# A change to a kernel

A Trainium2 kernel in raw Bass. Each change is traced through the code before it is run; then its result is given, and at the end why.

## The inputs

From the reference program:

~~~python
D_MODEL = 1024
BATCH = 1
SEQ = 1024
DEPTH = 2
CTX_LEN = 256
GRID_W = 64
SWA_HEADS = 4
SWA_KV_HEADS = 2
SWA_HEAD_DIM = 64
SWA_WINDOW = 128
SWA_BLOCK = 128
DN_HEADS = 4
DN_HEAD_DIM = 64
DN_CONV = 5
DN_CHUNK = 64
RET_HEADS = 4
RET_QK_DIM = 32
RET_V_DIM = 64
RET_CHUNK = 64
MLA_HEADS = 4
MLA_Q_RANK = 256
MLA_KV_RANK = 128
MLA_NOPE_DIM = 64
MLA_ROPE_DIM = 32
MLA_V_DIM = 64
MLA_BLOCK = 128
D_FF = 4 * D_MODEL
ROPE_BASE = 10000.0
NORM_EPS = 1e-6
LN_EPS = 1e-5
DEEPNORM_ALPHA = (2 * DEPTH) ** 0.25
DEEPNORM_BETA = (8 * DEPTH) ** -0.25
SWA_Q = SWA_HEADS * SWA_HEAD_DIM
SWA_KV = SWA_KV_HEADS * SWA_HEAD_DIM
DN_W = DN_HEADS * DN_HEAD_DIM
RET_QK = RET_HEADS * RET_QK_DIM
RET_V = RET_HEADS * RET_V_DIM
MLA_OUT = MLA_HEADS * MLA_V_DIM
MIX_WIDTH = SWA_Q + DN_W + RET_V + MLA_OUT
IN_SPLITS = (SWA_Q, SWA_KV, SWA_KV, 3 * DN_W, DN_W, 4 * DN_HEADS, RET_QK, RET_QK, RET_V, RET_V,
             MLA_Q_RANK, MLA_KV_RANK, MLA_ROPE_DIM)
IN_WIDTH = sum(IN_SPLITS)
~~~

The reference program's inputs, by name, type and shape:

~~~text
x: float32 [1, 1024, 1024]
c: float32 [1, 1024]
ctx: float32 [1, 256, 1024]
c_ctx: float32 [1024]
ada_w: float32 [2, 1024, 6144]
ada_b: float32 [2, 6144]
w_in: float32 [2, 1024, 2736]
swa_sink: float32 [2, 4]
dn_conv_w: float32 [2, 5, 768]
dn_a_log: float32 [2, 2, 4]
dn_dt_bias: float32 [2, 2, 4]
dn_norm_g: float32 [2, 64]
ret_log1m_gamma: float32 [2, 2, 4]
ret_norm_g: float32 [2, 256]
mla_q_norm: float32 [2, 256]
mla_w_uq: float32 [2, 256, 384]
mla_kv_norm: float32 [2, 128]
mla_w_ukv: float32 [2, 128, 512]
w_out: float32 [2, 1024, 1024]
ln1_g: float32 [2, 1024]
ln1_b: float32 [2, 1024]
w_ff1: float32 [2, 1024, 4096]
w_ff2: float32 [2, 4096, 1024]
ln2_g: float32 [2, 1024]
ln2_b: float32 [2, 1024]
~~~

## The kernel

This version passes the check below. Parts that the changes do not touch are left out, as marked.

~~~python
from contextlib import ExitStack, contextmanager
import numpy as np
import concourse.bass as bass
from concourse import mybir
ALU = mybir.AluOpType
ACT = mybir.ActivationFunctionType
AX = mybir.AxisListType
F32 = mybir.dt.float32
F32R = mybir.dt.float32r
P = 128
DM = 1024
KT = DM // P
NCTX, NLAT = 256, 1024
NTOK = NCTX + NLAT
NT = NTOK // P
CT = NCTX // P
DEPTH = 2
GRID_W = 64
H = 4
# ... lines 20 to 22 left out
HALF = KT * CW // 2
ALPHA = float((2 * DEPTH) ** 0.25)
# ... lines 25 to 32 stand in the diff
for calls in ADA_WITH:
    STREAM += ([] if STREAM else 4 * ["ada"]) + 2 * ["half"] + 2 * len(calls) * ["ada"] + (PREP_HALVES - 2 + OUT_HALVES) * ["half"]
ADA_AT = [n for n, kind in enumerate(STREAM) if kind == "ada"][::2]
HALF_AT = [n for n, kind in enumerate(STREAM) if kind == "half"]
# ... lines 37 to 42 left out
def chunk_params():
    at, out = 0, {}
# ... lines 45 to 66 left out
def constants():
# ... lines 68 to 70 left out
    out = {
# ... lines 72 to 78 left out
        "heads_diag": (a // 32) == (np.arange(256)[None, :] // 64),
        "pick": (i[:, None] % 32) == np.arange(2)[None, :],
        "rope": rope_tables(),
    }
    return {k: np.ascontiguousarray(v, dtype=f).reshape(P, -1) for k, v in out.items()}
# ... lines 84 to 100 stand in the diff
    for j in range(4):
        for h in range(2):
            gather[ch // 64 == h, j, 2 * j + h] = 64.0 if j < 2 else 1.0
            widen[ch % 32 == 2 * j + h, j, 64 * h:64 * h + 64] = 1.0
    eps = np.where(ch % 32 < 4, 4 * 64 * EPS, 4 * EPS).astype(f)
    return np.concatenate([gather.reshape(P, -1), widen.reshape(P, -1), eps[:, None]], 1)
def spread(ap, axis, n):
    shape = list(ap.shape)
    shape.insert(axis, n)
    return ap.unsqueeze(axis).broadcast_to(shape)
class Lane:
    def __init__(self, eng, name, sems, book):
        self.e, self.name, self.sems, self.book = eng, name, sems, book
        self.seen, self.at = {}, {}
        self.i, self.times, self.loops, self.n, self.base, self.phase = None, 1, 0, 0, 0, 0
    def nth(self, name, k=1, per=0):
        v = self.seen.get(name, 0) + k
        return v + self.i * per if per and self.i is not None else v
    def passed(self, name, n):
        self.seen[name] = self.seen.get(name, 0) + n
    def tally(self, name, n=1):
        key = (self.phase, name)
        self.book["new"][key] = self.book["new"].get(key, 0) + n * self.times
        return n
    def link(self, ins):
        self.n += 1
        ins.then_inc(self.sems["chain_" + self.name], 1)
        v = self.base + self.n
        if self.i is not None:
            v = v + self.i * self.book["links"].get((self.name, self.loops), 1)
        self.e.wait_ge(self.sems["chain_" + self.name], v)
    @contextmanager
    def loop(self, count, signals=(), down_from=None):
        self.base, self.n, self.times = self.base + self.n, 0, count
        if down_from is not None:
            tile = self.e.alloc_register(f"down_{self.name}_{self.loops}")
# ... lines 137 to 158 left out
        self.seen = dict(self.at)
SEM_NAMES = [
# ... lines 161 to 168 left out
    "r_kz", "r_kv", "r_state", "r_stage", "r_o",
    "g_tanh", "g_veps", "g_rstd", "g_y",
# ... lines 171 to 178 stand in the diff
        sb = lambda name, shape: ctx.enter_context(nc.sbuf_tensor(name, shape, F32))
        ps = ctx.enter_context(nc.psum_tensor("ps", [P, 8, 512], F32))
        sems = {n: ctx.enter_context(nc.semaphore(n)) for n in SEM_NAMES}
        cshape = {"ident": 128, "tri": 256, "upto": 256, "ones": 128, "rel": 256, "age": 256,
                  "left": 2, "heads_diag": 256, "pick": 2, "rope": NT * 128}
        consts = sb("consts", [P, sum(cshape.values())])
        cst, at = {}, 0
        for n_, w_ in cshape.items():
            cst[n_] = consts[:, at:at + w_]
            at += w_
        ident, ones = cst["ident"], cst["ones"]
        two = lambda n_: cst[n_].rearrange("p (a b) -> p a b", a=2)
        tri, upto, rel, age = (two(n_) for n_ in ("tri", "upto", "rel", "age"))
# ... lines 192 to 200 left out
        with ExitStack() as once:
            Xn, Hn, Yn, ring, temp = (once.enter_context(nc.sbuf_tensor(n, s_, F32)) for n, s_ in shapes.items())
        Xn_r, Hn_r, Yn_r, ring_r, temp_r = (ctx.enter_context(nc.sbuf_tensor(n + "_parts", s_, F32R)) for n, s_ in shapes.items())
# ... lines 204 to 208 left out
        def cut(region, base, *shape):
            n = int(np.prod(shape))
            ap = region[:, base:base + n]
            if len(shape) == 2:
                ap = ap.rearrange("p (a b) -> p a b", a=shape[0])
            if len(shape) == 3:
                ap = ap.rearrange("p (a b c) -> p a b c", a=shape[0], b=shape[1])
            return ap, base + n
# ... lines 217 to 246 left out
        m_k, b0 = cut(Yn, 0, H, NTOK)
        m_v, b1 = cut(Yn, b0, NT, 256)
# ... lines 249 to 257 left out
        for _ in range(3):
# ... lines 259 to 282 left out
        r_qs, _ = cut(temp, 0, 2, 2, P)
# ... lines 284 to 290 left out
        PADDED = NTOK + 8
        raw, i0 = cut(temp, 0, 6, PADDED)
        d_z, i1 = cut(temp, i0, NT, 256)
        d_ab, i2 = cut(temp, i1, NT, 16)
# ... lines 295 to 301 stand in the diff
        g_exp, gap = cut(Hn, gap, 3, P)
        d_bt, j6 = cut(Hn, j1 + PADDED - 4, NT, 8)
        d_x, j7 = cut(Hn, j6, NT, 8)
        d_w, j8 = cut(Hn, j7, NT, 8)
        norm_segments = [(320 * s_, 320 * s_ + 320) for s_ in range(4)]
        cv_y, _ = cut(Yn, 2 * NTOK, PADDED - 4)
        ringf = ring[:].rearrange("p a b -> p (a b)")
# ... lines 309 to 311 left out
        n_widen, l2 = cut(ringf, l2, 4, P)
        n_eps, l3 = cut(ringf, l2, 1)
        n_root, l4 = cut(ringf, l3, 320)
        assert l4 <= 2 * KT * CW
        sc, y0, r0_ = [], 2 * NTOK, 0
# ... lines 317 to 324 stand in the diff
                    half_, r0_ = cut(ringf, r0_, H, P)
                    b[n_].append(half_)
            for n_ in ("keg", "kt", "wt", "vn"):
# ... lines 328 to 334 left out
        H_hi, _ = cut(temp_r, 0, KT, NTOK)
        H_lo, _ = cut(Hn_r, 0, KT, NTOK)
        G_hi, _ = cut(Xn_r, 0, KT, NTOK)
        Y_lo, _ = cut(Yn_r, 0, KT, NTOK)
# ... lines 339 to 342 left out
        half = [ring[:, s, 0:HALF] for s in range(2)]
        half_lo = [ring_r[:, s, 0:HALF] for s in range(2)]
        half_hi = [ring_r[:, s, HALF:2 * HALF] for s in range(2)]
        ln_r, _ = cut(temp, 2048, 3, 512)
        squares, _ = cut(temp, 0, KT, NTOK)
# ... lines 348 to 437 left out
        def latent_users(L):
            units = latent_units(L)
            chunks, first = latent_chunks(units)
            at_, users = latent_ada(L), []
# ... lines 442 to 447 left out
        def gate_col(q, t):
            return 16 * q + t
        def gate_exp(kind, q, t):
            return g_exp[:, kind, :].rearrange("p (h n) -> p h n", h=H)[:, :, gate_col(q, t)]
        scan_tiles = [(s_, CT - 1 - s_) for s_ in range(CT)] + [(CT + s_, NT - 1 - s_) for s_ in range(NT - CT)]
        def scan_banks(s_, q):
            return (4, 5) if (s_, q) == (0, 1) else (6, 7)
        def scan_plan():
# ... lines 456 to 478 stand in the diff
                lane.e.sem_inc(sems[n_], k_)
        def x_saved(n_):
# ... lines 481 to 550 left out
                            sp.dma_start(d["kept"][:, ks, lo - NCTX:hi - NCTX], X[:, ks, lo:hi]).then_inc(sems[f"x_part_{2 * c + b}"], 16)
# ... lines 552 to 559 left out
                    sp.dma_start(X[:, :, NCTX:NTOK], d["kept"]).then_inc(sems["x_back"], 16)
# ... lines 561 to 583 left out
        def _(pe):
# ... lines 585 to 606 left out
                m.then_inc(sems["prod"], tally("prod"))
# ... lines 608 to 618 left out
                m.then_inc(sems["prod"], tally("prod"))
# ... lines 620 to 964 left out
            def dn_scan():
                blocks = [slice(0, 64), slice(64, P)]
                for what, s_, q, lv in scan_plan():
                    b, now, tile = sc[q], s_ % 2, scan_tiles[s_][q]
                    at_, inv, cols = b["at"][now], b["inv"][now], slice(tile * P, (tile + 1) * P)
# ... lines 970 to 980 stand in the diff
                                rows, at_row = blocks[g], 32 * (2 * g + e) + gate_col(q, tile)
                                m = pe.matmul(ps[:, bank, e * P:(e + 1) * P], ident[rows, at_row:at_row + 1].broadcast_to([64, P]), g_row[rows, q, :],
# ... lines 983 to 1053 stand in the diff
                        m.then_inc(sems[f"u_wmm{q}"], tally(f"u_wmm{q}"))
                    if what == "v":
                        pe.wait_ge(sems[f"u_wsb{q}"], nth(f"u_wsb{q}", s_ + 1))
# ... lines 1057 to 1065 left out
                        m.then_inc(sems[f"u_vmm{q}"], tally(f"u_vmm{q}"))
                    if what == "o":
                        pe.wait_ge(sems[f"u_vsb{q}"], nth(f"u_vsb{q}", s_ + 1))
                        pe.wait_ge(sems[f"u_kt{q}"], nth(f"u_kt{q}", s_ + 1))
# ... lines 1070 to 1148 left out
                            product(4 + n_ % 4, w, j, (U_hi, U_lo), FW // P, lo, hi).then_inc(sems["prod"], tally("prod"))
# ... lines 1150 to 1159 left out
                    product(n_ % 4, up_weights(s), j, (H_hi, H_lo), KT, *cols[c], hooks.get(n_, {})).then_inc(sems["prod"], tally("prod"))
# ... lines 1161 to 1175 left out
                                product(n_ % 4, up_weights(s), j, (H_hi, H_lo), KT, lo, hi).then_inc(sems["prod"], tally("prod"))
# ... lines 1177 to 1187 left out
                            product(n_ % 4, up_weights(s), j, (H_hi, H_lo), KT, lo, hi).then_inc(sems["prod"], tally("prod"))
# ... lines 1189 to 1207 left out
                    product(4 + n_ % 4, w, j % 4, (U_hi, U_lo), FW // P, lo, hi, hooks.get((j, lo, hi), {})).then_inc(sems["prod"], tally("prod"))
# ... lines 1209 to 1254 left out
        def _(act):
# ... lines 1256 to 1260 left out
            def flat(ap):
                return ap.rearrange("p a b -> p (a b)")
# ... lines 1263 to 1475 left out
                            act.wait_ge(sems["prod"], nth("prod", n_ + 1 - 2))
# ... lines 1477 to 1492 left out
            def dn_norm():
# ... lines 1494 to 1513 left out
                A(n_root, ps[:, 0, 0:320], ACT.Sqrt, bias=n_eps, scale=1.0).then_inc(sems["d_root"], tally("d_root"))
# ... lines 1515 to 1517 left out
                A(flat(d_w), flat(d_w), ACT.Ln).then_inc(sems["dn_gates2"], tally("dn_gates2"))
# ... lines 1519 to 1521 left out
                A(flat(g_row), ps[:, 5, 2 * P:4 * P], ACT.Copy)
                A(g_exp[:, 2, :], ps[:, 5, P:2 * P], ACT.Exp)
# ... lines 1524 to 1559 stand in the diff
            def gate(g_, L):
                lo, hi = tokens(L)[0]
                sq = flat(g_["sq"])
# ... lines 1563 to 1565 left out
                A(flat(g_["th"]), flat(g_["z"]), ACT.Tanh, scale=0.5).then_inc(sems["g_tanh"], tally("g_tanh"))
# ... lines 1567 to 1570 left out
                for c in range(NT // 2):
# ... lines 1572 to 1578 left out
                    A(Y[:, g_["rows"]:g_["rows"] + 2, 2 * c * P:2 * (c + 1) * P], ps[:, 5 + c % 2, :].rearrange("p (a b) -> p a b", a=2), ACT.Copy,
                      scale=g_["gain"]).then_inc(sems["yT_sb"], tally("yT_sb"))
# ... lines 1581 to 1589 left out
                    act.wait_ge(sems["prod"], nth("prod", 2 * len(cols) * (i + 1)))
# ... lines 1591 to 1626 left out
                    act.wait_ge(sems["prod"], nth("prod", n_ + 1, per and all_))
# ... lines 1628 to 1729 left out
                act.dma_start(Hn[:, j0:j1], d["levels"]).then_inc(sems["masks_in"], 16)
# ... lines 1731 to 1742 left out
        def _(dve):
# ... lines 1744 to 1748 left out
            def flat(ap):
                return ap.rearrange("p a b -> p (a b)")
# ... lines 1751 to 2020 left out
                            dve.wait_ge(sems["prod"], nth("prod", n_ + 1 - 2))
# ... lines 2022 to 2038 left out
            def dn_norm():
# ... lines 2040 to 2073 left out
                TT(g_exp[:, 1, :], ps[:, 5, P:2 * P], flat(g_tok), ALU.subtract).then_inc(sems["dn_gate_sb"], tally("dn_gate_sb"))
            def dn_scan():
                hd = lambda ap: ap.rearrange("p (h c) -> p h c", h=H)
                grams = [ps[:, n_:n_ + 2, :].rearrange("p e (a j c) -> p e a j c", a=2, j=2) for n_ in (4, 6)]
                by_half = lambda ap: ap.rearrange("p (j e) c -> p e j c", e=2)
# ... lines 2079 to 2110 stand in the diff
                        dve.wait_ge(sems[f"u_omm{q}"], nth(f"u_omm{q}", s_ + 1))
                        dve.wait_ge(sems[f"u_kept{q}"], nth(f"u_kept{q}", s_ + 1))
# ... lines 2113 to 2121 stand in the diff
                    n_ = NT * H // 2
                    dve.wait_ge(sems["sq_done"], nth("sq_done", c + 1))
# ... lines 2124 to 2219 left out
                    dve.wait_ge(sems["prod"], nth("prod", n_ + 1))
# ... lines 2221 to 2253 left out
                    dve.wait_ge(sems["prod"], nth("prod", up + n_ + 1))
# ... lines 2255 to 2265 left out
                        dve.wait_ge(sems["prod"], nth("prod", up + n_ + 1, up + down))
# ... lines 2267 to 2292 left out
                    dve.wait_ge(sems["prod"], nth("prod", up + n_ + 1))
# ... lines 2294 to 2354 left out
        def _(pool):
# ... lines 2356 to 2396 left out
            def retention():
# ... lines 2398 to 2404 left out
                for s_ in range(NT + 1):
                    if s_ < NT:
                        if s_ >= 2:
                            pool.wait_ge(sems["pv"], nth("pv", s_ - 1))
                        TT(r_qs[:, s_ % 2, :, :], spread(r_qkT[:, 0, tile_cols(ret_order[s_])], 1, 2), r_xi, ALU.mult).then_inc(sems["r_stage"], tally("r_stage"))
                    if s_:
                        of = slice(4 * ((s_ - 1) % 2), 4 * ((s_ - 1) % 2) + 4)
                        pool.wait_ge(sems["ss"], nth("ss", s_))
                        link(TS(rs[:, of], ss[:, of], 1.0 / 64, EPS, ALU.mult, ALU.add))
                        TT(rs2[:, of], rs[:, of], mhalf[:, 0:4], ALU.pow).then_inc(sems["rstd"], tally("rstd"))
# ... lines 2415 to 2418 left out
            def swa_attention(L):
                units, chunks, first, plan = swa_plan(L)
                for what, n_, ci in plan:
                    if what == "soft":
                        t, j = units[n_]
                        n_k = len(swa_keys(t)[0])
# ... lines 2425 to 2458 stand in the diff
                        TT(hd(b["keg"]), hd(kv_tok[:, tile, 0:256]), spread(gate_exp(0, q, tile), 2, 64), ALU.mult).then_inc(sems[f"u_keg{q}"], tally(f"u_keg{q}"))
                    if what == "kt":
# ... lines 2461 to 2466 stand in the diff
                    link(TT(by(half_hi[s]), by(half[s]), spread(ones, 1, HALF // P), ALU.mult))
                    TT(half_lo[s], half[s], half_hi[s].bitcast(F32), ALU.subtract).then_inc(sems["split"], tally("split"))
# ... lines 2469 to 2550 left out
    rows = lambda a: np.broadcast_to(np.ravel(a)[None, :], (P, np.size(a)))
# ... lines 2552 to 2590 left out
        d["kept"] = nc.dram_tensor("kept_x", (P, KT, NLAT), F32, kind="Internal").ap()
# ... lines 2592 to 2601 left out
~~~

## The check

Each version is built for the chip and then run in the instruction-level simulator with its race detector on. The run must end, and the outputs must be finite and agree with the reference within bounds. A version can fail by a data race, a semaphore race, a deadlock, NaN or inf, wrong values, a read of memory that it has not written, or a refusal by the build. The simulator fills memory that was never written with NaN and refuses most reads of bytes that still belong to an earlier tile.

## Change 1, to the kernel above

~~~diff
--- before.py
+++ after.py
@@ -25,8 +25,8 @@
 LN_EPS, EPS = 1e-5, 1e-6
 MIX_EPS = LN_EPS / ALPHA ** 2
 NEG = -1e30
-LEVELS = 7
-SCAN_MASKS = 7
+LEVELS = 5
+SCAN_MASKS = LEVELS + 1
 ADA_WITH = [[(0, 2), (0, 3), (0, 4), (0, 5), (1, 0), (1, 1)], [(1, 2), (1, 3), (1, 4), (1, 5)]]
 PREP_HALVES, OUT_HALVES = 11, 4
 STREAM = []
@@ -84,17 +84,19 @@
 def level_masks():
     i = np.arange(P)
     c, s = i[:, None], i[None, :]
-    out = np.zeros((P, 2, SCAN_MASKS, 64), np.float32)
+    out = np.zeros((P, 2, SCAN_MASKS, 32), np.float32)
     def packed(full):
-        return np.concatenate([full[0:64, 0:64], full[64:P, 64:P]], 0)
-    for lv in range(LEVELS - 1):
+        return np.concatenate([full[a:a + 32, a:a + 32] for a in range(0, P, 32)], 0)
+    for lv in range(LEVELS):
         same = (c >> (lv + 1)) == (s >> (lv + 1))
         lower = -1.0 * (same & (((c >> lv) & 1) == 1) & (((s >> lv) & 1) == 0))
         upper = -1.0 * (same & (((c >> lv) & 1) == 0) & (((s >> lv) & 1) == 1))
         for q in range(2):
             out[:, q, lv] = packed((lower, upper)[1 - q if lv == 0 else q])
-    out[:, :, LEVELS - 1] = packed(c == s)[:, None, :]
-    return out.reshape(P, -1)
+    out[:, :, LEVELS] = packed(c == s)[:, None, :]
+    in_pair = (i[:, None] // 32) % 2 == np.arange(64)[None, :] // 32
+    in_four = i[:, None] // 32 == np.arange(P)[None, :] // 32
+    return np.concatenate([out.reshape(P, -1), in_pair, in_four], 1).astype(np.float32)
 def norm_selectors():
     ch, r, f = np.arange(P), np.arange(32), np.float32
     gather, widen = np.zeros((P, 4, 32), f), np.zeros((P, 4, P), f)
@@ -171,8 +173,8 @@
     "c_y", "sel_in", "d_wide", "dn_ready", "d_sq", "d_sum", "d_root", "d_norm", "dn_gates",
     "dn_gates2", "dn_gate_mm", "dn_gate_sb", "r_ready", "sk",
 ] + [f"{n}{d}" for d in range(2) for n in (
-    "u_g", "u_arg", "u_dt", "u_gram", "u_first", "u_ymm", "u_ysb", "u_umm", "u_lower", "u_upper", "u_xmm", "u_xsb",
-    "u_zmm", "u_full", "u_keg", "u_wmm", "u_wsb", "u_vmm", "u_vsb", "u_omm", "u_done", "u_at", "u_kt", "u_kept")]
+    "u_g", "u_decay", "u_staged", "u_gram", "u_kq", "u_ymm", "u_ysb", "u_umm", "u_lower", "u_upper",
+    "u_wide", "u_far", "u_lmm", "u_inv", "u_acc", "u_keg", "u_wmm", "u_wsb", "u_vmm", "u_vsb", "u_omm", "u_done", "u_kt", "u_kept")]
 CREDITS = {"pe": {}, "dve": {}, "act": {}, "pool": {}}
 def build(nc, d, book):
     with ExitStack() as ctx:
@@ -295,7 +297,9 @@
         assert i1 == AB_AT and i2 <= 10448
         d_o = temp[:, 4 * PADDED:4 * PADDED + NT * 256].rearrange("p (t c) -> p t c", t=NT)
         kv_tok, j0 = cut(Hn, 0, NT, 512)
-        levels, j1 = cut(Hn, j0, 2, SCAN_MASKS, 64)
+        levels, j1 = cut(Hn, j0, 2, SCAN_MASKS, 32)
+        in_pair, j1 = cut(Hn, j1, 2, 32)
+        in_four, j1 = cut(Hn, j1, 4, 32)
         d_lg, gap = cut(Hn, j1, H, 32)
         g_row, gap = cut(Hn, gap, 2, P)
         g_tok, gap = cut(Hn, gap, H, 32)
@@ -317,8 +321,11 @@
         spare = j8
         for q_ in range(2):
             b = {}
-            for n_ in ("lower", "upper", "step", "first"):
-                b[n_], r0_ = cut(ringf, r0_, H, 64)
+            for n_ in ("lower", "upper", "first"):
+                b[n_], r0_ = cut(ringf, r0_, H, 32)
+            b["step"], _ = cut(ringf, r0_, H, 32)
+            b["far"], r0_ = cut(ringf, r0_, H, 64)
+            b["half"], r0_ = cut(ringf, r0_, H, 64)
             for n_ in ("at", "qkd", "inv"):
                 b[n_] = []
                 for _ in range(2):
@@ -456,23 +463,34 @@
             both = lambda what, s_, lv=0: [(what, s_, 0, lv), (what, s_, 1, lv)]
             one = lambda what, s_, q: [(what, s_, q, 0)]
             plan = []
-            for what in ("gsum", "arg", "exp", "gram", "at", "first"):
+            for what in ("gsum", "arg", "exp", "mask", "gram", "at", "qkd", "first"):
                 plan += both(what, 0)
-            plan += one("gsum", 1, 0) + both("seed", 0)
+            for what in ("gsum", "arg", "exp", "mask"):
+                plan += one(what, 1, 0)
+            plan += both("seed", 0)
             for s_ in range(NT):
                 late = lambda what, q: one(what, s_ - 1, q) if s_ else []
                 soon = lambda what, q: one(what, s_ + 1, q) if s_ + 1 < NT else []
                 then = lambda what, q: one(what, s_ + 2, q) if s_ + 2 < NT else []
                 y, u = (lambda lv, w_=w_: both(w_, s_, lv) for w_ in "yu")
-                plan += late("w", 0) + y(1) + late("w", 1) + late("kept", 0) + late("kept", 1) + soon("arg", 0)
-                plan += late("v", 0) + soon("exp", 0) + u(1) + y(2) + late("o", 0) + both("keg", s_) + soon("gram", 0)
-                plan += u(2) + late("out", 0) + soon("at", 0) + late("v", 1) + y(3) + soon("gsum", 1)
-                plan += u(3) + soon("first", 0) + soon("arg", 1) + y(4) + soon("exp", 1) + late("o", 1) + soon("gram", 1)
-                plan += u(4) + late("out", 1) + soon("at", 1) + y(5) + soon("first", 1) + u(5) + both("kt", s_)
-                plan += then("gsum", 0) + soon("seed", 0) + [("x", s_, 0, 0)] + soon("seed", 1) + [("z", s_, 0, 0)]
-            for what in ("w", "kept", "v", "o", "out"):
+                plan += late("w", 0) + y(1) + late("w", 1) + late("kept", 0) + late("kept", 1)
+                plan += u(1) + late("v", 0) + soon("gram", 0) + soon("at", 0)
+                plan += y(2) + late("v", 1) + late("o", 0)
+                plan += u(2) + late("out", 0) + late("o", 1) + soon("qkd", 0) + soon("first", 0)
+                plan += y(3) + soon("gsum", 1) + late("out", 1)
+                plan += u(3) + soon("arg", 1) + soon("exp", 1) + soon("mask", 1) + late("acc", 0)
+                plan += y(4) + soon("gram", 1) + both("keg", s_)
+                plan += u(4) + [("a", s_, 0, 0)] + soon("at", 1) + late("acc", 1)
+                plan += [("b", s_, 0, 0)] + soon("qkd", 1) + soon("first", 1) + then("gsum", 0)
+                plan += [("x", s_, 0, 0)] + soon("seed", 0) + both("kt", s_) + then("arg", 0) + then("exp", 0) + then("mask", 0)
+                plan += [("z", s_, 0, 0)] + soon("seed", 1)
+            for what in ("w", "kept", "v", "o", "out", "acc"):
                 plan += both(what, NT - 1)
             return plan
+        blocks32 = [slice(32 * n_, 32 * n_ + 32) for n_ in range(4)]
+        blocks64 = [slice(0, 64), slice(64, P)]
+        def pair_of(q, c):
+            return (2 * c, 2 * c + 1) if q == 0 else (2 * c + 1, 2 * c)
         block = ctx.enter_context(nc.Block())
         def start(lane):
             for n_, k_ in CREDITS[lane.name].items():
@@ -970,11 +988,12 @@
                     pair, prod, tail = ps[:, q, :], ps[:, 2 + q, :], ps[:, 4 + q, :]
                     upper = b["first"] if lv == 1 else b["upper"]
                     of = lambda h: slice(h * 64, (h + 1) * 64)
+                    of32 = lambda h: slice(h * 32, (h + 1) * 32)
                     if what == "gsum":
                         if s_:
-                            pe.wait_ge(sems[f"u_at{1 - q}"], nth(f"u_at{1 - q}", s_ + q))
+                            pe.wait_ge(sems[f"u_kq{1 - q}"], nth(f"u_kq{1 - q}", 2 * (s_ + q)))
                         if (s_, q) == (1, 0):
-                            pe.wait_ge(sems["u_at0"], nth("u_at0", 1))
+                            pe.wait_ge(sems["u_kq0"], nth("u_kq0", 2))
                         b0, b1 = scan_banks(s_, q)
                         for e in range(2):
                             for g, bank in enumerate((b0, b1)):
@@ -983,71 +1002,99 @@
                                               start=True, stop=True, skip_group_check=True)
                         m.then_inc(sems[f"u_g{q}"], tally(f"u_g{q}"))
                     if what == "gram":
-                        pe.wait_ge(sems[f"u_arg{q}"], nth(f"u_arg{q}", s_ + 1))
+                        pe.wait_ge(sems[f"u_decay{q}"], nth(f"u_decay{q}", 2 * s_ + 1))
                         for h in range(H):
                             rows = slice(64 * (h % 2), 64 * (h % 2) + 64)
                             out = ps[:, scan_banks(s_, q)[h % 2], :].rearrange("p (a j c) -> p a j c", a=2, j=2)[:, :, h // 2, :]
                             m = pe.matmul(out, raw[rows, 2 + h // 2, cols], raw[rows, h // 2:h // 2 + 3:2, cols], start=True, stop=True)
                         m.then_inc(sems[f"u_gram{q}"], tally(f"u_gram{q}"))
                     if what == "seed":
-                        pe.wait_ge(sems[f"u_first{q}"], nth(f"u_first{q}", s_ + 1))
+                        pe.wait_ge(sems[f"u_staged{q}"], nth(f"u_staged{q}", 2 * s_ + 2))
                         if s_:
-                            pe.wait_ge(sems[f"u_lower{q}"], nth(f"u_lower{q}", 6 * s_))
-                            pe.wait_ge(sems[f"u_upper{q}"], nth(f"u_upper{q}", 5 * s_))
+                            pe.wait_ge(sems[f"u_wide{q}"], nth(f"u_wide{q}", 2 * s_ - 1))
+                            pe.wait_ge(sems[f"u_wide{q}"], nth(f"u_wide{q}", 2 * s_))
+                            pe.wait_ge(sems[f"u_inv{q}"], nth(f"u_inv{q}", 3 * s_ - 1))
                         for h in range(H):
-                            for r in blocks:
-                                pe.matmul(pair[r, h * 64:(h + 1) * 64], b["first"][r, h, :], ident[r, r],
-                                          start=(h == 0), stop=False, skip_group_check=True)
-                        for r in blocks:
-                            m = pe.matmul(pair[r, 256:512], ident[r, r], b["first"][r].rearrange("p h c -> p (h c)"),
+                            for r in blocks32:
+                                pe.matmul(pair[r, of32(h)], b["first"][r, h, :], ident[r, r], start=(h == 0), stop=False, skip_group_check=True)
+                        for r in blocks32:
+                            m = pe.matmul(pair[r, P:2 * P], ident[r, r], b["first"][r].rearrange("p h c -> p (h c)"),
                                           start=False, stop=False, skip_group_check=True)
                         m.then_inc(sems[f"u_umm{q}"], tally(f"u_umm{q}"))
                     if what == "y":
                         if lv == 1 and s_:
-                            pe.wait_ge(sems[f"u_full{q}"], nth(f"u_full{q}", s_))
-                        pe.wait_ge(sems[f"u_lower{q}"], nth(f"u_lower{q}", 6 * s_ + lv))
+                            pe.wait_ge(sems[f"u_inv{q}"], nth(f"u_inv{q}", 3 * s_))
+                        pe.wait_ge(sems[f"u_lower{q}"], nth(f"u_lower{q}", 4 * s_ + lv))
                         for h in range(H):
-                            for r in blocks:
-                                m = pe.matmul(prod[r, of(h)], at_[r, h, r], b["lower"][r, h, :], start=True, stop=True, skip_group_check=True)
+                            for r in blocks32:
+                                m = pe.matmul(prod[r, of32(h)], at_[r, h, r], b["lower"][r, h, :], start=True, stop=True, skip_group_check=True)
                         m.then_inc(sems[f"u_ymm{q}"], tally(f"u_ymm{q}"))
                     if what == "u":
-                        pe.wait_ge(sems[f"u_ysb{q}"], nth(f"u_ysb{q}", 5 * s_ + lv))
+                        pe.wait_ge(sems[f"u_ysb{q}"], nth(f"u_ysb{q}", 4 * s_ + lv))
                         if lv > 1:
-                            pe.wait_ge(sems[f"u_upper{q}"], nth(f"u_upper{q}", 5 * s_ + lv - 1))
+                            pe.wait_ge(sems[f"u_upper{q}"], nth(f"u_upper{q}", 3 * s_ + lv - 1))
                         for h in range(H):
-                            for r in blocks:
-                                pe.matmul(pair[r, of(h)], upper[r, h, :], b["step"][r, h, :], start=False, stop=(lv == 5), skip_group_check=True)
+                            for r in blocks32:
+                                pe.matmul(pair[r, of32(h)], upper[r, h, :], b["step"][r, h, :], start=False, stop=(lv == 4), skip_group_check=True)
                         for h in range(H):
-                            for r in blocks:
-                                m = pe.matmul(pair[r, 256 + h * 64:320 + h * 64], b["step"][r, h, :], upper[r, h, :],
-                                              start=False, stop=(lv == 5), skip_group_check=True)
+                            for r in blocks32:
+                                m = pe.matmul(pair[r, P + 32 * h:P + 32 * h + 32], b["step"][r, h, :], upper[r, h, :],
+                                              start=False, stop=(lv == 4), skip_group_check=True)
                         m.then_inc(sems[f"u_umm{q}"], tally(f"u_umm{q}"))
+                    if what == "a":
+                        for q_ in range(2):
+                            pe.wait_ge(sems[f"u_wide{q_}"], nth(f"u_wide{q_}", 2 * s_ + 1))
+                            for h in range(H):
+                                for c in range(2):
+                                    have, off = (blocks32[n_] for n_ in pair_of(q_, c))
+                                    m = pe.matmul(ps[off, 2 + q_, of32(h)], sc[q_]["at"][now][have, h, off],
+                                                  sc[q_]["half"][have, h, 32 * q_:32 * q_ + 32],
+                                                  start=True, stop=True, skip_group_check=True)
+                            m.then_inc(sems[f"u_lmm{q_}"], tally(f"u_lmm{q_}"))
+                    if what == "b":
+                        for q_ in range(2):
+                            pe.wait_ge(sems[f"u_far{q_}"], nth(f"u_far{q_}", 2 * s_ + 1))
+                            pe.wait_ge(sems[f"u_wide{q_}"], nth(f"u_wide{q_}", 2 * s_ + 2))
+                            step, full = sc[q_]["step"], sc[q_]["inv"][now]
+                            off = blocks32[pair_of(q_, q_)[1]]
+                            for h in range(H):
+                                m = pe.matmul(ps[off, 2 + q_, 256 + 32 * h:288 + 32 * h], full[off, h, off], step[off, h, :],
+                                              start=True, stop=True, skip_group_check=True)
+                            m.then_inc(sems[f"u_lmm{q_}"], tally(f"u_lmm{q_}"))
+                            for h in range(H):
+                                for c in range(2):
+                                    have, off = (blocks32[n_] for n_ in pair_of(q_, c))
+                                    m = pe.matmul(ps[have, q_, 256 + 32 * h:288 + 32 * h], step[off, h, :], full[off, h, off],
+                                                  start=True, stop=True, skip_group_check=True)
+                            m.then_inc(sems[f"u_lmm{q_}"], tally(f"u_lmm{q_}"))
                     if what == "x":
                         for q_ in range(2):
-                            pe.wait_ge(sems[f"u_lower{q_}"], nth(f"u_lower{q_}", 6 * s_ + 6))
+                            pe.wait_ge(sems[f"u_inv{q_}"], nth(f"u_inv{q_}", 3 * s_ + 1))
                         for h in range(H):
                             for q_ in range(2):
-                                have, off = blocks[q_], blocks[1 - q_]
-                                m = pe.matmul(ps[off, 2 + q_, of(h)], sc[q_]["at"][now][have, h, off], sc[q_]["lower"][have, h, :],
+                                have, off = blocks64[q_], blocks64[1 - q_]
+                                m = pe.matmul(ps[off, 2 + q_, of(h)], sc[q_]["at"][now][have, h, off], sc[q_]["half"][have, h, :],
                                               start=True, stop=True, skip_group_check=True)
                                 if h == H - 1:
-                                    m.then_inc(sems[f"u_xmm{q_}"], tally(f"u_xmm{q_}"))
+                                    m.then_inc(sems[f"u_lmm{q_}"], tally(f"u_lmm{q_}"))
                     if what == "z":
                         for q_ in range(2):
-                            pe.wait_ge(sems[f"u_xsb{q_}"], nth(f"u_xsb{q_}", s_ + 1))
-                            pe.wait_ge(sems[f"u_upper{q_}"], nth(f"u_upper{q_}", 5 * s_ + 5))
+                            pe.wait_ge(sems[f"u_far{q_}"], nth(f"u_far{q_}", 2 * s_ + 2))
+                            pe.wait_ge(sems[f"u_inv{q_}"], nth(f"u_inv{q_}", 3 * s_ + 2))
                         for h in range(H):
                             for q_ in range(2):
-                                have, off = blocks[q_], blocks[1 - q_]
-                                m = pe.matmul(ps[have, 2 + q_, of(h)], sc[q_]["step"][off, h, :], sc[q_]["inv"][now][off, h, off],
+                                have, off = blocks64[q_], blocks64[1 - q_]
+                                m = pe.matmul(ps[have, 2 + q_, of(h)], sc[q_]["far"][off, h, :], sc[q_]["inv"][now][off, h, off],
                                               start=True, stop=True, skip_group_check=True)
                                 if h == H - 1:
-                                    m.then_inc(sems[f"u_zmm{q_}"], tally(f"u_zmm{q_}"))
+                                    m.then_inc(sems[f"u_lmm{q_}"], tally(f"u_lmm{q_}"))
                     if what == "w":
                         pe.wait_ge(sems[f"u_keg{q}"], nth(f"u_keg{q}", s_ + 1))
-                        pe.wait_ge(sems[f"u_full{q}"], nth(f"u_full{q}", s_ + 1))
+                        pe.wait_ge(sems[f"u_inv{q}"], nth(f"u_inv{q}", 3 * s_ + 3))
                         if s_:
                             pe.wait_ge(sems[f"u_done{q}"], nth(f"u_done{q}", s_))
+                        else:
+                            pe.wait_ge(sems["u_kq1"], nth("u_kq1", 2))
                         for h in range(H):
                             m = pe.matmul(tail[blocks[h % 2], (h // 2) * P:(h // 2 + 1) * P], b["keg"][:, of(h)],
                                           inv[:, h, :], start=True, stop=True, skip_group_check=True)
@@ -1524,36 +1571,53 @@
                 A(g_exp[:, 0:2, :], g_exp[:, 0:2, :], ACT.Exp)
                 turned(NT - 1)
             def dn_scan():
-                blocks = [slice(0, 64), slice(64, P)]
+                hd32 = lambda ap: ap.rearrange("p (h c) -> p h c", h=H)
                 for what, s_, q, lv in scan_plan():
-                    b = sc[q]
+                    b, tile = sc[q], scan_tiles[s_][q]
+                    if what == "arg":
+                        act.wait_ge(sems[f"u_g{q}"], nth(f"u_g{q}", s_ + 1))
+                        if s_:
+                            act.wait_ge(sems[f"u_kq{q}"], nth(f"u_kq{q}", 2 * s_))
+                        at_col = gate_col(q, tile)
+                        for h in range(H):
+                            rows_ = ps[:, scan_banks(s_, q)[h // 2], (h % 2) * P:(h % 2 + 1) * P]
+                            m = A(b["ex"][:, h, :], rows_, ACT.Relu, bias=g_tok[:, h, at_col:at_col + 1], scale=-1.0)
+                        ln.link(m)
+                        act.sem_inc(sems[f"u_decay{q}"], tally(f"u_decay{q}"))
                     if what == "exp":
-                        act.wait_ge(sems[f"u_arg{q}"], nth(f"u_arg{q}", s_ + 1))
-                        A(flat(b["ex"]), flat(b["ex"]), ACT.Exp).then_inc(sems[f"u_dt{q}"], tally(f"u_dt{q}"))
-                    if what in ("seed", "u"):
-                        act.wait_ge(sems[f"u_umm{q}"], nth(f"u_umm{q}", 6 * s_ + lv + 1))
-                        if what == "seed" and s_:
-                            act.wait_ge(sems[f"u_xmm{q}"], nth(f"u_xmm{q}", s_))
-                        A(flat(b["lower"]), ps[:, q, 0:256], ACT.Copy).then_inc(sems[f"u_lower{q}"], tally(f"u_lower{q}"))
-                        if lv in (1, 2, 3, 4):
-                            A(flat(b["upper"]), ps[:, q, 256:512], ACT.Copy).then_inc(sems[f"u_upper{q}"], tally(f"u_upper{q}"))
-                        if lv == 5:
-                            if s_ >= 2:
-                                act.wait_ge(sems[f"u_vmm{q}"], nth(f"u_vmm{q}", s_ - 1))
-                            for r in blocks:
-                                m = A(b["inv"][s_ % 2][r, :, r], ps[r, q, 256:512].rearrange("p (h c) -> p h c", h=H), ACT.Copy)
-                            m.then_inc(sems[f"u_upper{q}"], tally(f"u_upper{q}"))
+                        A(flat(b["ex"]), flat(b["ex"]), ACT.Exp, scale=-1.0).then_inc(sems[f"u_decay{q}"], tally(f"u_decay{q}"))
+                    if what == "seed" or (what == "u" and lv < 4):
+                        act.wait_ge(sems[f"u_umm{q}"], nth(f"u_umm{q}", 5 * s_ + lv + 1))
+                        A(flat(b["lower"]), ps[:, q, 0:P], ACT.Copy).then_inc(sems[f"u_lower{q}"], tally(f"u_lower{q}"))
+                        if lv:
+                            A(flat(b["upper"]), ps[:, q, P:2 * P], ACT.Copy).then_inc(sems[f"u_upper{q}"], tally(f"u_upper{q}"))
+                    if what == "a":
+                        for q_ in range(2):
+                            act.wait_ge(sems[f"u_lmm{q_}"], nth(f"u_lmm{q_}", 5 * s_ + 1))
+                            A(flat(sc[q_]["step"]), ps[:, 2 + q_, 0:P], ACT.Copy, scale=-1.0).then_inc(sems[f"u_far{q_}"], tally(f"u_far{q_}"))
+                    if what == "b":
+                        for q_ in range(2):
+                            have, off = (blocks32[n_] for n_ in pair_of(q_, q_))
+                            act.wait_ge(sems[f"u_lmm{q_}"], nth(f"u_lmm{q_}", 5 * s_ + 2))
+                            A(sc[q_]["half"][off, :, 32 * q_:32 * q_ + 32], hd32(ps[off, 2 + q_, 256:256 + P]), ACT.Copy)\
+                                .then_inc(sems[f"u_inv{q_}"], tally(f"u_inv{q_}"))
+                        for q_ in range(2):
+                            act.wait_ge(sems[f"u_lmm{q_}"], nth(f"u_lmm{q_}", 5 * s_ + 3))
+                            for c in range(2):
+                                have, off = (blocks32[n_] for n_ in pair_of(q_, c))
+                                m = A(sc[q_]["inv"][s_ % 2][have, :, off], hd32(ps[have, q_, 256:256 + P]), ACT.Copy)
+                            m.then_inc(sems[f"u_inv{q_}"], tally(f"u_inv{q_}"))
                     if what == "x":
                         for q_ in range(2):
-                            off = blocks[1 - q_]
-                            act.wait_ge(sems[f"u_xmm{q_}"], nth(f"u_xmm{q_}", s_ + 1))
-                            A(flat(sc[q_]["step"])[off], ps[off, 2 + q_, 0:256], ACT.Copy, scale=-1.0).then_inc(sems[f"u_xsb{q_}"], tally(f"u_xsb{q_}"))
+                            off = blocks64[1 - q_]
+                            act.wait_ge(sems[f"u_lmm{q_}"], nth(f"u_lmm{q_}", 5 * s_ + 4))
+                            A(flat(sc[q_]["far"])[off], ps[off, 2 + q_, 0:256], ACT.Copy, scale=-1.0).then_inc(sems[f"u_far{q_}"], tally(f"u_far{q_}"))
                     if what == "z":
                         for q_ in range(2):
-                            have, off = blocks[q_], blocks[1 - q_]
-                            act.wait_ge(sems[f"u_zmm{q_}"], nth(f"u_zmm{q_}", s_ + 1))
+                            have, off = blocks64[q_], blocks64[1 - q_]
+                            act.wait_ge(sems[f"u_lmm{q_}"], nth(f"u_lmm{q_}", 5 * s_ + 5))
                             A(sc[q_]["inv"][s_ % 2][have, :, off], ps[have, 2 + q_, 0:256].rearrange("p (h c) -> p h c", h=H), ACT.Copy)\
-                                .then_inc(sems[f"u_full{q_}"], tally(f"u_full{q_}"))
+                                .then_inc(sems[f"u_inv{q_}"], tally(f"u_inv{q_}"))
                     if what == "w":
                         act.wait_ge(sems[f"u_wmm{q}"], nth(f"u_wmm{q}", s_ + 1))
                         A(b["wt"], ps[:, 4 + q, 0:256], ACT.Copy, scale=-1.0).then_inc(sems[f"u_wsb{q}"], tally(f"u_wsb{q}"))
@@ -2079,32 +2143,37 @@
                 for what, s_, q, lv in scan_plan():
                     b, now, tile = sc[q], s_ % 2, scan_tiles[s_][q]
                     at_, eg, tail = b["at"][now], gate_exp(0, q, tile), ps[:, 4 + q, :]
-                    b0, b1 = scan_banks(s_, q)
-                    gram = grams[(b0 - 4) // 2]
-                    if what == "arg":
-                        dve.wait_ge(sems[f"u_g{q}"], nth(f"u_g{q}", s_ + 1))
-                        if s_:
-                            dve.wait_ge(sems[f"u_dt{q}"], nth(f"u_dt{q}", s_))
-                        for h in range(H):
-                            rows_ = ps[:, (b0, b1)[h // 2], (h % 2) * P:(h % 2 + 1) * P]
-                            at_col = gate_col(q, tile)
-                            m = STT(b["ex"][:, h, :], rows_, g_tok[:, h, at_col:at_col + 1], upto[:, q, :], ALU.subtract, ALU.min)
-                        m.then_inc(sems[f"u_arg{q}"], tally(f"u_arg{q}"))
+                    gram = grams[(scan_banks(s_, q)[0] - 4) // 2]
                     if what == "at":
                         dve.wait_ge(sems[f"u_gram{q}"], nth(f"u_gram{q}", s_ + 1))
-                        dve.wait_ge(sems[f"u_dt{q}"], nth(f"u_dt{q}", s_ + 1))
+                        dve.wait_ge(sems[f"u_staged{q}"], nth(f"u_staged{q}", 2 * s_ + 1))
+                        if s_ >= 2:
+                            dve.wait_ge(sems[f"u_lmm{q}"], nth(f"u_lmm{q}", 5 * s_ - 6))
+                        for h in range(H):
+                            m = STT(at_[:, h, :], gram[:, h % 2, 1, h // 2, :], d_bt[:, tile, 4 * q + h:4 * q + h + 1], b["ex"][:, h, :],
+                                    ALU.mult, ALU.mult)
+                        m.then_inc(sems[f"u_kq{q}"], tally(f"u_kq{q}"))
+                    if what == "qkd":
                         if s_ >= 2:
                             dve.wait_ge(sems[f"u_omm{q}"], nth(f"u_omm{q}", s_ - 1))
-                            dve.wait_ge(sems[f"u_xmm{q}"], nth(f"u_xmm{q}", s_ - 1))
-                        for h in range(H):
-                            STT(at_[:, h, :], gram[:, h % 2, 1, h // 2, :], d_bt[:, tile, 4 * q + h:4 * q + h + 1], b["ex"][:, h, :],
-                                ALU.mult, ALU.mult)
-                        TT(by_half(b["qkd"][now]), gram[:, :, 0, :, :], by_half(b["ex"]), ALU.mult).then_inc(sems[f"u_at{q}"], tally(f"u_at{q}"))
+                        TT(by_half(b["qkd"][now]), gram[:, :, 0, :, :], by_half(b["ex"]), ALU.mult).then_inc(sems[f"u_kq{q}"], tally(f"u_kq{q}"))
                     if what == "y":
-                        dve.wait_ge(sems[f"u_ymm{q}"], nth(f"u_ymm{q}", 5 * s_ + lv))
-                        TT(b["step"], hd(ps[:, 2 + q, 0:256]), spread(levels[:, q, lv, :], 1, H), ALU.mult).then_inc(sems[f"u_ysb{q}"], tally(f"u_ysb{q}"))
+                        dve.wait_ge(sems[f"u_ymm{q}"], nth(f"u_ymm{q}", 4 * s_ + lv))
+                        TT(b["step"], hd(ps[:, 2 + q, 0:P]), spread(levels[:, q, lv, :], 1, H), ALU.mult).then_inc(sems[f"u_ysb{q}"], tally(f"u_ysb{q}"))
+                    if what == "u" and lv == 4:
+                        dve.wait_ge(sems[f"u_umm{q}"], nth(f"u_umm{q}", 5 * s_ + 5))
+                        TT(b["half"].rearrange("p h (n c) -> p h n c", n=2), spread(hd(ps[:, q, 0:P]), 2, 2), spread(in_pair, 1, H), ALU.mult)\
+                            .then_inc(sems[f"u_wide{q}"], tally(f"u_wide{q}"))
+                    if what == "a":
+                        for q_ in range(2):
+                            if s_ >= 2:
+                                dve.wait_ge(sems[f"u_vmm{q_}"], nth(f"u_vmm{q_}", s_ - 1))
+                            TT(sc[q_]["inv"][now].rearrange("p h (n c) -> p h n c", n=4), spread(hd(ps[:, q_, P:2 * P]), 2, 4), spread(in_four, 1, H), ALU.mult)\
+                                .then_inc(sems[f"u_wide{q_}"], tally(f"u_wide{q_}"))
                     if what == "v":
                         dve.wait_ge(sems[f"u_vmm{q}"], nth(f"u_vmm{q}", s_ + 1))
+                        if s_:
+                            dve.wait_ge(sems[f"u_acc{q}"], nth(f"u_acc{q}", s_))
                         TT(b["o"], hd(tail[:, 0:256]), spread(eg, 2, 64), ALU.mult)
                         TT(hd(b["vn"]), hd(tail[:, 256:512]), spread(d_bt[:, tile, 4 * q:4 * q + 4], 2, 64), ALU.mult).then_inc(sems[f"u_vsb{q}"], tally(f"u_vsb{q}"))
                     if what == "out":
@@ -2113,9 +2182,7 @@
                         for e in range(2):
                             rows = slice(64 * e, 64 * e + 64)
                             TT(b["S"][rows, :, rows], b["kept"].rearrange("p (j c) -> p j c", j=2)[rows, :, rows], tail[rows, 0:P].rearrange("p (j c) -> p j c", j=2), ALU.add)
-                        link(TT(flat(b["o"]), tail[:, 256:512], flat(b["o"]), ALU.add))
-                        link(TT(d_o[:, tile, :], d_o[:, tile, :], flat(b["o"]), ALU.add))
-                        dve.sem_inc(sems[f"u_done{q}"], tally(f"u_done{q}"))
+                        TT(flat(b["o"]), tail[:, 256:512], flat(b["o"]), ALU.add).then_inc(sems[f"u_done{q}"], tally(f"u_done{q}"))
             def gate(g_):
                 heads, th = (lambda ap, n: ap.rearrange("p (h c) -> p h c", h=n)), flat(g_["th"])
                 for c in range(2):
@@ -2425,34 +2492,31 @@
                         if n_ >= 3:
                             pool.wait_ge(sems["pT_mm"], nth("pT_mm", first[n_ - 2]))
                         COPY(s_p[n_ % 3][:, :, n_k * P], nsink[:, 2 * j:2 * j + 2]).then_inc(sems["s_sink"], tally("s_sink"))
-            def off_diagonal(q):
-                return (slice(64, P), slice(0, 64)) if q == 0 else (slice(0, 64), slice(64, P))
             def dn_stage():
                 pool.wait_ge(sems["qkT_mm"], nth("qkT_mm", NT // 2))
                 pool.memset(d_o[:], 0.0)
                 for q in range(2):
                     pool.memset(sc[q]["S"], 0.0)
-                rows, cols = off_diagonal(1)
-                for full in sc[1]["inv"]:
-                    pool.memset(full[rows, :, cols], 0.0)
             def dn_scan():
                 hd = lambda ap: ap.rearrange("p (h c) -> p h c", h=H)
-                rows, cols = off_diagonal(0)
-                for full in sc[0]["inv"]:
-                    link(pool.memset(full[rows, :, cols], 0.0))
                 for what, s_, q, lv in scan_plan():
                     b, now, tile = sc[q], s_ % 2, scan_tiles[s_][q]
+                    if what == "mask":
+                        pool.wait_ge(sems[f"u_decay{q}"], nth(f"u_decay{q}", 2 * s_ + 2))
+                        TT(b["ex"], b["ex"], spread(tri[:, q, :], 1, H), ALU.mult).then_inc(sems[f"u_staged{q}"], tally(f"u_staged{q}"))
                     if what == "first":
-                        pool.wait_ge(sems[f"u_at{q}"], nth(f"u_at{q}", s_ + 1))
+                        pool.wait_ge(sems[f"u_kq{q}"], nth(f"u_kq{q}", 2 * s_ + 1))
                         if s_:
-                            pool.wait_ge(sems[f"u_umm{q}"], nth(f"u_umm{q}", 6 * s_ - 4))
-                        for r in (slice(0, 64), slice(64, P)):
+                            pool.wait_ge(sems[f"u_umm{q}"], nth(f"u_umm{q}", 5 * s_ - 3))
+                        link(pool.drain())
+                        for r in blocks32:
                             link(TT(b["first"][r], b["at"][now][r, :, r], spread(levels[r, q, 0, :], 1, H), ALU.mult))
-                        TT(b["first"], b["first"], spread(levels[:, q, 6, :], 1, H), ALU.add).then_inc(sems[f"u_first{q}"], tally(f"u_first{q}"))
+                        TT(b["first"], b["first"], spread(levels[:, q, LEVELS, :], 1, H), ALU.add).then_inc(sems[f"u_staged{q}"], tally(f"u_staged{q}"))
                     if what == "kept":
                         if s_:
                             pool.wait_ge(sems[f"u_done{q}"], nth(f"u_done{q}", s_))
-                        TT(hd(b["kept"]), hd(b["S"].rearrange("p a b -> p (a b)")), spread(gate_exp(2, q, tile), 2, 64), ALU.mult)                            .then_inc(sems[f"u_kept{q}"], tally(f"u_kept{q}"))
+                        TT(hd(b["kept"]), hd(b["S"].rearrange("p a b -> p (a b)")), spread(gate_exp(2, q, tile), 2, 64), ALU.mult)\
+                            .then_inc(sems[f"u_kept{q}"], tally(f"u_kept{q}"))
                     if what == "keg":
                         if s_:
                             pool.wait_ge(sems[f"u_wmm{q}"], nth(f"u_wmm{q}", s_))
@@ -2461,6 +2525,10 @@
                         if s_:
                             pool.wait_ge(sems[f"u_omm{q}"], nth(f"u_omm{q}", s_))
                         TT(hd(b["kt"]), hd(kv_tok[:, tile, 0:256]), spread(gate_exp(1, q, tile), 2, 64), ALU.mult).then_inc(sems[f"u_kt{q}"], tally(f"u_kt{q}"))
+                    if what == "acc":
+                        pool.wait_ge(sems[f"u_done{q}"], nth(f"u_done{q}", s_ + 1))
+                        link(TT(d_o[:, tile, :], d_o[:, tile, :], b["o"].rearrange("p h c -> p (h c)"), ALU.add))
+                        pool.sem_inc(sems[f"u_acc{q}"], tally(f"u_acc{q}"))
             def mlp(L):
                 def split(s):
                     by = lambda ap: ap.rearrange("p (a b) -> p a b", b=P)
~~~

### Trace

1. The diff, hunk by hunk.
- Constants: `LEVELS` 7→5, `SCAN_MASKS` = 6.
- `level_masks`: 32-wide masks, then 64 `in_pair` and 128 `in_four` columns, 2·6·32+64+128 = 576.
- Semaphores: `u_arg, u_dt, u_at, u_first, u_xmm, u_xsb, u_zmm, u_full` go; `u_decay, u_staged, u_kq, u_wide, u_far, u_lmm, u_inv, u_acc` come.
- SBUF cuts: `levels`, `in_pair`, `in_four` in `Hn`; `step` shares its base with `far`; `half` is new.
- `scan_plan`: new order with `mask`, `qkd`, `a`, `b`, `acc`.
- PE: 32-row doubling, merges `a`/`b` (banks q and 2+q), then `x`/`z`.
- ACT: takes `arg`, negated `exp`, merge copies.
- DVE: `at` and `qkd` split, block-masked `half`/`inv`; `out` no longer adds into `d_o`.
- Pool: `inv` memsets removed; `mask`, a drain in `first`, and `acc` added; `acc` adds `b["o"]` into `d_o`.

2. Do the mask sizes agree? `j0:j1` becomes 384+64+128 = 576 columns, equal to the array width. Ring use per direction goes from 4·256 = 1024 to 3·128+256+256 = 896 floats ahead of `at`. The semaphore name count per direction is 24 before and after.

3. Per-tile counts. `u_umm`: seed + 4 = 5; ACT waits `5 * s_ + lv + 1`, DVE `5 * s_ + 5`. `u_lower`: seed and u1..u3 = 4, and `y` waits 4s+lv. `u_upper`: 3, and `u` waits 3s+lv-1. `u_ymm`/`u_ysb`: 4. `u_lmm`: a 1, b 2, x 1, z 1 = 5, with ACT waiting +1, +2, +3, +4, +5. `u_inv`: b half, b inv, z = 3; x waits 3s+1, z 3s+2, w 3s+3. `u_wide` and `u_far` are 2 each. At s=0, s=4 and s=9 the targets are met by those increments and no others.

4. Decay chain at s=0, q=0: `arg` makes `u_decay` 1, `exp` 2, Pool `mask` waits 2 and makes `u_staged` 1, `at` waits 1 and makes `u_kq` 1, `first` waits 1 and makes `u_staged` 2, seed waits 2. For (1,0), `arg` waits `u_kq0` ≥ 2, so `ex` has been read; `mask` gives staged 3, which `at` awaits. Every producer sits earlier in the plan. No cycle.

5. Banks 6 and 7 are shared by `gsum`. `gsum`(s+1,1) waits `u_kq0` ≥ 2(s+2), supplied by `soon("qkd", 0)` before `y(3)`. `gsum`(s+2,0) waits `u_kq1` ≥ 2(s+2), from `soon("qkd", 1)` just ahead. Banks 4 and 5 at (0,1) meet `w` at s=0: `pe.wait_ge(sems["u_kq1"], nth("u_kq1", 2))` holds it back.

6. Can the merges collide in a bank? `a` writes bank 2+q after the last `u_ysb` was awaited. `b` writes bank 2+q after `u_far` and bank q after `u_wide` 2s+2, so DVE has finished reading. `x` waits for the `half` copy. The next seed waits `u_wide` 2s and `u_inv` 3s-1, which is the ACT read of bank q. The next `y(1)` waits `u_inv` 3s. Within one step, matmuls from different 32-row blocks write different quadrants, and the Trainium skill's PSUM page places the collision within one bank × quadrant.

7. Accumulation bits: seed uses `start=(h == 0)` per quadrant. That clears the bank's bits there; later heads and the upper half find clear bits and overwrite, then the `u` products add. `b` uses start=True in the same bank only after accumulation ended.

8. Does `far` overwrite live `step`? ACT writes `far` after `u_lmm` 5s+4, and PE, whose matmuls complete in order, has then finished `b`. DVE rewrites `step` at the next `y(1)`, after PE has passed `u_far` 2s+2. `half` is rewritten only after the next tile's fifth `u_umm`, behind `x` on PE.

9. Block positions. q=0: `pair_of(0,0)` = (0,1), rows 32–63, half columns 0:32. q=1: `pair_of(1,1)` = (3,2), rows 64–95, columns 32:64. Those are the off-diagonals of the 64-blocks that `x` reads. Off-diagonal zeros of `inv` now come from the `in_four` product over the whole tile, so the removed memsets are not needed for values.

10. Decay arithmetic: exp(-relu(g−rows)) = exp(min(rows−g, 0)), then multiplied by `tri`. It equals the old form if `tri` marks the allowed entries `upto` allowed; both definitions are left out.

11. The removed Pool links also put the `S` and `d_o` memsets behind a wait. `link(pool.drain())` in `first` at s=0 does that before any `kept`, and seed's `u_staged` carries it to PE.

12. `o` reads `qkd`, once covered by `u_at`. PE waits `u_vsb` s+1, raised by DVE after `qkd`(s) in its strict FIFO. Closed.

13. `d_o` has a new writer. Before, DVE ran `link(TT(d_o[:, tile, :], ...))` and only then `dve.sem_inc(sems[f"u_done{q}"])`. Now `u_done` is raised by the `b["o"]` add, and Pool runs `link(TT(d_o[:, tile, :], ...))` followed by `pool.sem_inc(sems[f"u_acc{q}"])`. Who waits for `u_acc`? Only DVE `v`: `nth(f"u_acc{q}", s_)` under `if s_`. With NT=10 the largest wait is 9.

14. The tenth `acc` of each direction raises `u_acc` to 10 and nothing printed waits for it. The plan ends with `"out", "acc"`, so these are the last writes to `d_o`: tile 9 for q=0 and tile 2 for q=1 (`NT - 1 - s_` over eight latent steps: 9 down to 2).

15. Does something else order the reader? After the scan `gate` forms squares, signalled by `sq_done`, and normalises the mixer output. Its entry lines are left out, and no hunk touches them or anything after the scan. A line that already existed cannot name `u_acc`. It needed only DVE's completion, for which `u_done` was the signal. `u_done` at 10 now fires before `acc` starts, since `acc` waits for that same value. A reader so released runs beside Pool's read-modify-write. Only an unrelated Pool signal issued after the scan could cover it, and none is printed.

16. Other `acc` edges: `v`(s) waits `u_acc` ≥ s before rewriting `o`; both directions' adds are linked on Pool, so tiles visited twice do not race each other.

17. Weighing. Counts, banks, aliases and block positions close. What stays open is the handoff of `d_o` from Pool to the gate: the completion signal did not move with the write. The race detector should report that before values are compared. The remaining doubt is the unprinted gate entry. The forecast is a data race on `d_o`.

Verdict before the run: it fails with a data race (chance of passing: 34 in 100).

### Result

The version passed the check. It also gave the right result on a Trainium2 chip.

## Why change 1 passed

A near version failed with a data race:

~~~text
RaceCondition: Serialization hazard (Pool instruction with Q7 core 2 reading SBUF partitions 32-47 then Pool instruction with Q7 core 0 reading SBUF partitions 32-47): the earlier instruction is Pool instruction #116 and engine Pool is only synchronized with Pool instructions through #115 when the current instruction issues; two Q7 cores both reading, or both writing, the same 16 SBUF partitions at the same time can corrupt data and hang the Pool engine (seen on trn2 hardware). Make the Pool engine wait for the earlier instruction's completion before it issues the current one.
Earlier instruction:
[cut]
~~~

From that version to this one (the hunks that bear on the fault; one other is left out):

~~~diff
--- before.py
+++ after.py
@@ -132,7 +132,4 @@
             v = v + self.i * self.book["links"].get((self.name, self.loops), 1)
         self.e.wait_ge(self.sems["chain_" + self.name], v)
-    def mark(self, ins):
-        self.n += 1
-        ins.then_inc(self.sems["chain_" + self.name], 1)
     @contextmanager
     def loop(self, count, signals=(), down_from=None):
@@ -2512,10 +2509,7 @@
                         if s_:
                             pool.wait_ge(sems[f"u_umm{q}"], nth(f"u_umm{q}", 5 * s_ - 3))
+                        link(pool.drain())
                         for r in blocks32:
-                            m = TT(b["first"][r], b["at"][now][r, :, r], spread(levels[r, q, 0, :], 1, H), ALU.mult)
-                            if r is blocks32[3]:
-                                link(m)
-                            else:
-                                ln.mark(m)
+                            link(TT(b["first"][r], b["at"][now][r, :, r], spread(levels[r, q, 0, :], 1, H), ALU.mult))
                         TT(b["first"], b["first"], spread(levels[:, q, LEVELS, :], 1, H), ALU.add).then_inc(sems[f"u_staged{q}"], tally(f"u_staged{q}"))
                     if what == "kept":
~~~

The riskiest place is Pool's `first`, now four operations of 32 rows. A full-width Pool operation gives partitions 32-47 to core 2; the block starting at row 32 gives them to core 0.

In the near version, `first` issued its first three blocks with `ln.mark(m)`, which increments the chain but does not wait; only the fourth was linked. The pair is likely `mask` for (0,1), then the second block of `first` for (0,0). The wait on `u_kq0` reaches back through `at` and `u_staged0` only to `mask` (0,0). `mask` (0,1) is the next Pool instruction, which fits "only synchronized ... through #115" with #116 outstanding.

Here `link(pool.drain())` waits for all earlier Pool work before any block, and `link(TT(b["first"][r], ...))` waits after each. Only the wait before the second block and the wait before the full-width final `TT` are needed by this rule. Whether the drain or the per-block links alone would pass was not run. In the kernel before the change, each 64-row `TT` was linked, so the wait after the first block likely protected the second. That kernel had no `mask` step on Pool, so this particular pair did not exist there.

The trace in hindsight. The forecast was wrong. Steps 13 to 15 raised a `d_o` race and step 17 rested on it. Step 15 assumed that the reader relied on `u_done` alone: "A line that already existed cannot name `u_acc`". That shows only that the reader does not use this name, not that nothing orders it. The printed `link(TT(d_o[:, tile, :], ...))` makes Pool itself wait for the add, so any later Pool signal would carry it. With the reader's entry unprinted, the point was open, not a finding; the clean run found no such race.

Step 11 visited `link(pool.drain())` but saw it only as a cover for the memsets of `S` and `d_o`. No step asked which Q7 core serves rows 32, 64 and 96 in `for r in blocks32`. The start-0 `TT` in `mask` for q=1, placed between `mask` (0,0) and `first` (0,0) with no wait on it from `u_kq0`, showed the hazard and the drain's purpose.

To carry over. When a Pool operation is cut into blocks that start at different partitions, check that Pool waits for every earlier Pool instruction on those partitions under another core numbering, and again before the next full-width one. A handoff whose reader is not printed is an open question, not a race.
